# A change to a kernel

A Trainium2 kernel in raw Bass. Each change is traced through the code before it is run; then its result is given, and at the end why.

## The inputs

From the reference program:

~~~python
D_MODEL = 1024
BATCH = 1
SEQ = 256
DEPTH = 2
CHUNK = 64
Q_BLOCK = 128
NORM_EPS = 1e-6
N_MIXERS = 2
N_GDN_LAYERS = (DEPTH + 1) // 2
N_MLA_LAYERS = DEPTH // 2
GDN_K_HEADS = D_MODEL // 128
GDN_V_HEADS = 2 * GDN_K_HEADS
GDN_HEAD_K = 128
GDN_HEAD_V = 128
GDN_CONV = 4
GDN_KEY_DIM = GDN_K_HEADS * GDN_HEAD_K
GDN_VAL_DIM = GDN_V_HEADS * GDN_HEAD_V
GDN_CONV_DIM = 2 * GDN_KEY_DIM + GDN_VAL_DIM
GDN_IN_DIM = GDN_CONV_DIM + GDN_VAL_DIM + 2 * GDN_V_HEADS
MLA_HEADS = D_MODEL // 128
MLA_Q_RANK = 3 * D_MODEL // 8
MLA_KV_RANK = D_MODEL // 4
MLA_NOPE = 128
MLA_ROPE = 64
MLA_V = 128
MLA_IN_DIM = MLA_Q_RANK + MLA_KV_RANK + MLA_ROPE
ROPE_BASE = 10000.0
D_FF = -(-8 * D_MODEL // (3 * 256)) * 256
HEAD_DIM = 64
ROPE_THETA = 10000.0
BLOCK = 128
NEG_INF = -1e30
DA_HEADS = D_MODEL // (2 * HEAD_DIM)
DA_QK = DA_HEADS * 2 * HEAD_DIM
DA_V = DA_HEADS * 2 * HEAD_DIM
WINDOW = 128
SW_HEADS = D_MODEL // HEAD_DIM
SW_KV_HEADS = 4
SW_GROUP = SW_HEADS // SW_KV_HEADS
def setup_inputs(seed=0):
    out = dict(first_inputs(seed))
    for name, value in second_inputs(seed + 1).items():
        if name != "x":
            out[name + "_2"] = value
    return out
def setup_inputs(seed=0):
    import zlib
    import numpy as np
    out = dict(_drawn_inputs(seed))
    spreads = {}
    factors = {'gdn_out_norm': 2.866,
     'mla_q_norm': 8.0,
     'mla_kv_norm': 6.503,
     'ffn_norm_2': 3.323,
     'da_q_norm_2': 5.159,
     'da_k_norm_2': 5.117,
     'da_subln_2': 3.762,
     'kv_norm_2': 8.0,
     'k_norm_2': 8.0,
     'sw_q_norm_2': 8.0,
     'sw_sinks_2': 24.132}
    for name, (base, spread) in spreads.items():
        noise = np.random.default_rng([zlib.crc32(name.encode()), seed]).standard_normal(out[name].shape)
        drawn = base * np.exp(spread * noise) if base else spread * noise
        out[name] = __import__('jax').numpy.asarray(drawn.astype(out[name].dtype))
    for name, factor in factors.items():
        out[name] = (out[name] * factor).astype(out[name].dtype)
    return out
~~~

## The kernel

This version passes the check below. Parts that the changes do not touch are left out, as marked.

~~~python
from contextlib import ExitStack
import math
import concourse.bass as bass
from concourse import mybir
F32 = mybir.dt.float32
F32R = mybir.dt.float32r
I32 = mybir.dt.int32
BF16 = mybir.dt.bfloat16
ALU = mybir.AluOpType
ACT = mybir.ActivationFunctionType
AX_X = mybir.AxisListType.X
P = 128
SEQ = 256
T = SEQ // P
# ... lines 15 to 25 left out
TAPS = 4
GH = 4
GROUPS = VH // GH
GA = GH // 2
# ... lines 30 to 65 left out
for _name, _cols in [("ident", P), ("cum", P), ("ones", P), ("incl", P), ("level", LEVELS * P),
# ... lines 67 to 72 left out
for _name, _cols in [("ident", P), ("cum", P), ("ones", P), ("incl", P), ("level", 2 * P),
# ... lines 74 to 77 left out
class Signals:
    def __init__(self, sem):
# ... lines 80 to 96 left out
        self.hi = sem("hi")
        self.ffn_hi = sem("ffn_hi")
        self.ffn_prod = sem("ffn_prod")
        self.ffn_mm = sem("ffn_mm")
        self.ffn_tp = sem("ffn_tp")
# ... lines 102 to 123 left out
        self.ffn_sg = sem("ffn_sg")
        self.ffn_act = sem("ffn_act")
# ... lines 126 to 219 left out
class Rounds:
    def __init__(self, sem, name, rounds, scale, masks, dv, by=None):
        self.rounds, self.scale, self.masks, self.dv, self.by = rounds, scale, masks, dv, by
# ... lines 223 to 245 left out
def program(nc, a, out):
    with ExitStack() as ctx:
# ... lines 248 to 252 left out
        psum = ctx.enter_context(nc.psum_tensor("psum", [P, 8 * HALF], F32))
        B = [psum[:, i * HALF:(i + 1) * HALF] for i in range(8)]
# ... lines 255 to 262 left out
        work = sb("work", 11648)
# ... lines 264 to 276 left out
        def view(region, at, *shape):
            n = 1
            for d in shape:
                n *= d
            flat = region[:, at:at + n]
            names = "abcd"[:len(shape)]
            if len(shape) == 1:
                return flat
            return flat.rearrange(f"p ({' '.join(names)}) -> p {' '.join(names)}",
                                  **{c: d for c, d in zip(names[1:], shape[1:])})
# ... lines 287 to 289 left out
        ident, ones = const("ident"), const("ones")
# ... lines 291 to 304 left out
        ssq_y, rs, rs_x, rs_y = cell(T), cell(T), cell(T), cell(T)
        newton = [cell(16) for _ in range(2)]
        w_ready = [sem(f"w_ready{n}") for n in range(RING)]
        pieces = []
        def add(items):
            first = len(pieces)
            pieces.extend(items)
            return first
        def piece(w, k0, k, c0, n):
            assert k * n <= SLOT
            return k, n, w[k0 * P:(k0 + k) * P, c0:c0 + n].rearrange("(k p) n -> p k n", p=P)
        def quarters(w, cols):
            return [piece(w, 2 * r, 2, c0, n) for c0, n in cols for r in range(4)]
        def gate_and_up(w, r, c):
# ... lines 319 to 324 stand in the diff
            first = add([gate_and_up(wgu, r, c) for c in range(GU) for r in range(4)])
            return FeedForward(f, first, add_projection(wd, FT))
        def of_width(n, cols):
            return [(c * cols, cols) for c in range(n)]
        a_ba = add([piece(a["gdn_w_in"], 0, KC, QKV + VAL, 2 * VH)])
        def channel(i):
            g, j = divmod(i, GROUP_TILES)
            return (KH + GA * g + j, GA * g + j - GA, 2 * KH + GH * g + j - 2 * GA)[min(j // GA, 2)]
        tile_piece, z_piece = {}, {g: [] for g in range(GROUPS)}
        def add_tiles(first, past):
            for i in range(first, past):
# ... lines 336 to 356 left out
        a_kvup = add([piece(a["mla_w_kv_up"], k, 1, c * 1024, 1024) for c in range(2) for k in range(KVR // P)])
        a_qup = add([piece(a["mla_w_q_up"], k, 1, c * 768, 768) for c in range(2) for k in range(QR // P)])
        a_lout = add_projection(a["mla_w_out"], LH)
        ffns.append(add_ffn(1, a["ffn_w_gate_up"][1], a["ffn_w_down"][1]))
        a_da = add(quarters(a["da_w_qkv"], of_width(6, HALF)))
        a_dout = add_projection(a["da_w_o"], 8)
        ffns.append(add_ffn(2, a["w_gate_up_2"][0], a["w_down_2"][0]))
        a_kv = add(quarters(a["w_kv"], of_width(1, HALF)))
        a_swq = add(quarters(a["sw_w_q"], of_width(2, HALF)))
        a_sout = add_projection(a["sw_w_o"], 8)
        ffns.append(add_ffn(3, a["w_gate_up_2"][1], a["w_down_2"][1]))
# ... lines 368 to 374 stand in the diff
        qkvT = view(arena, 0, GROUPS, GROUP_TILES, SEQ)
        gd_z = [view(arena, 8192 + 2048 * (g % 2), T, GH * GD) for g in range(GROUPS)]
        gd_o = [view(arena, 9216 + 2048 * (g % 2), T, GH * GD) for g in range(GROUPS)]
        gd_oT = view(parts, 0, GROUPS, 2, GH, SEQ)
        cw = convw[:, :].rearrange("p (k t) -> p k t", k=TAPS)
        w_at = [0]
        def take(*shape):
            n = 1
            for d in shape:
                n *= d
            v = view(work, w_at[0], *shape)
# ... lines 386 to 393 left out
        og_junk = view(work, w_at[0] - 2 * GH * GD, T, GH, GD)
# ... lines 395 to 413 left out
        def scratch_of(name):
            flat = nc.dram_tensor(name, (T * GH + 1, PER_MATRIX), F32, kind="Internal").ap()
# ... lines 416 to 449 left out
        l_squares = view(work, 2048, T, QR + KVR)
        l_qrT = view(work, 7936, LH // 2, SEQ)
        lss, lat_rs = cell(2 * T), cell(2 * T)
        at_o = view(work, 0, T, D)
        at_oT = view(parts, 0, 2, 8, SEQ)
        at_s = view(work, 5632, 2, 2, 3 * P)
        at_pT = view(work, 7168, 2, 3 * P)
        at_maps = view(work, 4096, T, 2, P)
        nmax, esum, erecs = ([cell(4).rearrange("p (t j) -> p t j", t=T) for _ in range(2)] for _ in range(3))
        esink = [cell(4).rearrange("p (t j) -> p t j", t=T) for _ in range(4)]
        scratch = view(work, 6400, 4096)
        qk_sq = view(work, 6400, 2, T, HALF)
        rot = view(work, 8448, 4, T, HALF // 2)
# ... lines 463 to 472 left out
        sw_squares = view(work, 2048, 3, T, HALF)
# ... lines 474 to 479 left out
        zeros = view(work, 4096, P)
        posf = cell(4)
        rotary = view(work, 11264, 3, 2 * T, 32)
# ... lines 483 to 506 left out
        TURN = {k: n for n, k in enumerate(sorted(NORM_GAINS)[1:])}
        GAINED = {k: n for n, k in enumerate(k for k in TURN if k != 7)}
# ... lines 509 to 525 left out
        def pairs(flat):
            return flat.rearrange("p (q n) -> p q n", q=2)
# ... lines 528 to 533 left out
        def split_high(act, n):
# ... lines 535 to 539 left out
            if n in WEIGHT_GAINS:
                for q, row in enumerate(WEIGHT_GAINS[n]):
                    half = slice(q * HALF, (q + 1) * HALF)
                    last = nc.scalar.activation(piece_slot(w_high, n)[:, half], piece_slot(ring, n)[:, half], ACT.Copy,
                                                scale=gains[:, row:row + 1])
# ... lines 545 to 547 left out
        def split_low(dve, n):
# ... lines 549 to 551 left out
            if n in WEIGHT_GAINS:
                for q, row in enumerate(WEIGHT_GAINS[n]):
                    half = slice(q * HALF, (q + 1) * HALF)
                    last = nc.vector.scalar_tensor_tensor(piece_slot(w_low, n)[:, half], piece_slot(ring, n)[:, half], gains[:, row:row + 1],
                                                          piece_slot(w_high, n)[:, half].bitcast(F32), ALU.mult, ALU.subtract)
                last.then_inc(s.w_lo, 1)
                return
            nc.vector.tensor_tensor(piece_slot(w_low, n), piece_slot(ring, n), piece_slot(w_high, n).bitcast(F32),
                                    ALU.subtract).then_inc(s.w_lo, 1)
# ... lines 561 to 576 left out
        def fill_bank(pe, call, n):
            bank = B[call.banks[n % len(call.banks)]]
            if n >= len(call.banks):
                emptied(pe, call.base + n - len(call.banks))
            for src, col in call.fills[n][0]:
                rows, cols = src.shape[0], src.shape[1]
                last = nc.tensor.transpose(bank[0:cols, col:col + rows], src, ident[0:rows, 0:rows])
# ... lines 584 to 589 left out
        def empty_bank(eng, call, n, odd):
            outs = call.fills[n][1]
            g = call.base + n
            bank = B[call.banks[n % len(call.banks)]]
            if call.splits >= 0:
                if odd:
                    eng.wait_ge(s.tp_psum, g + 1)
                    for dst, col, n_cols, by in outs:
                        last = nc.scalar.activation(dst[:, 0, :], bank[:, col:col + n_cols], ACT.Copy,
                                                    scale=1.0 if by is None else by)
                    last.then_inc(s.hi, 1)
                else:
                    eng.wait_ge(s.hi, call.splits + n + 1)
                    for dst, col, n_cols, by in outs:
                        last = nc.vector.scalar_tensor_tensor(dst[:, 1, :], bank[:, col:col + n_cols],
                                                              1.0 if by is None else by, dst[:, 0, :].bitcast(F32),
                                                              ALU.mult, ALU.subtract)
# ... lines 607 to 611 left out
            for dst, col, n_cols, by in outs:
                src = bank[:, col:col + n_cols]
# ... lines 614 to 651 left out
        def outputs_of(A, bank=6):
            wide = A.dv + 1
            both_t = psum[:, bank * HALF:(bank + 2) * HALF].rearrange("p (t n) -> p t n", t=T)[:, :, 0:2 * wide]
# ... lines 655 to 664 left out
        sw_tables = [[tile_.rearrange("p (t n) -> p t n", t=T) for tile_ in tiles_] for tiles_ in (
            [work[:, 11264 + 64 * q:11328 + 64 * q] for q in range(4)],
            [work[:, 11520 + 64 * q:11584 + 64 * q] for q in range(2)] + [spare[:, 64 * q:64 * q + 64] for q in range(2)])]
        def rotate_gained(own, tt, src, dst, tables, steps=(0, 1, 2), read=None):
# ... lines 669 to 671 left out
            for step in steps[:]:
# ... lines 673 to 675 left out
                else:
# ... lines 677 to 679 left out
                    own(tt(o1, m[0], m[1], ALU.subtract))
                    return tt(o2, m[2], m[3], ALU.add)
        da_sq = view(work, 2048, DA_HEADS, T, P)
# ... lines 683 to 686 left out
        def rotate_maps(own, tt, at, side):
            x1, x2 = (at.rearrange("p t (h m two n) -> p t h m two n", m=2, two=2, n=32)[:, :, :, :, e, :] for e in range(2))
            m = [rot[:, q, :, :].rearrange("p t (h m n) -> p t h m n", m=2, n=32) for q in range(4)]
            for q, xx in enumerate((x1, x2, x2, x1)):
# ... lines 691 to 694 left out
            for t in range(T):
                own(tt(x1[:, t], m[0][:, t], m[1][:, t], ALU.subtract))
# ... lines 697 to 705 left out
        def rotate_chunk(own, tt, src, dst, pairs=halves_of, table=1):
            n = src.shape[2]
            c, si = (rope[:, table, f, :, :].unsqueeze(2).to_broadcast([P, T, n, 32]) for f in range(2))
            (x1, x2), (o1, o2) = pairs(src), pairs(dst)
            m = [rot[:, q, :, 0:n * 32].rearrange("p t (g n) -> p t g n", n=32) for q in range(4)]
            for q, (xx, yy) in enumerate([(x1, c), (x2, si), (x2, c), (x1, si)]):
                own(tt(m[q], xx, yy, ALU.mult))
            own.wait()
            own(tt(o1, m[0], m[1], ALU.subtract))
# ... lines 715 to 717 left out
        def _(sp):
            for t in range(T):
                sp.dma_start(x[:, t, :], a["x"][t * P:(t + 1) * P, :]).then_inc(s.x_loaded[t], 16)
            for n, (k, cols, src) in enumerate(pieces):
# ... lines 722 to 736 left out
        def _(pe):
            mm = nc.tensor.matmul
            def first_norm():
                for t in range(T):
                    pe.wait_ge(s.hn_v, t + 1)
                    for n, (ins, _) in enumerate(tp_norm0.fills):
                        for src, col in ins[t::T]:
                            last = nc.tensor.transpose(B[n][:, col:col + P], src, ident)
                        if t:
                            last.then_inc(s.tp_psum, 1)
            def turn_x(k, t):
                for h in range(2):
                    pe.wait_ge(s.x_ready, 4 * TURN[k] + 2 * t + h + 1)
                    for q in range(4):
                        f = 4 * h + q
                        last = nc.tensor.transpose(B[4 + 2 * t + h][:, q * P:(q + 1) * P], x[:, t, f * P:(f + 1) * P], ident)
# ... lines 753 to 759 left out
            def by_tokens(n0, cols, acc, free=None, src=hT, k=None, per=2, before=None, half=None):
# ... lines 761 to 777 left out
                for t in range(T):
                    if half:
                        free(t)
                    for r in range(KC // per):
# ... lines 782 to 788 left out
                        elif r == 0 and not half:
# ... lines 790 to 808 left out
            def projection(pr, src, k=None, ready=None, second=None, done=0):
                def part(n, t):
                    return projected(pr, src, n, t)
                for n in range(done, pr.pieces - TAIL):
# ... lines 813 to 834 left out
            def tile(i, first=0, past=KC):
                n = tile_piece[i]
                w = [slot[:, :].rearrange("p (k n) -> p k n", k=KC) for slot in (w_high[n % SPLIT], w_low[n % SPLIT])]
                if first == 0:
                    if i == 6:
                        pe.wait_ge(s.diff_ready, 1)
                    elif i >= 4:
                        pe.wait_ge(s.conv_done, {4: 2, 5: 2, 7: 5, 8: 6}.get(i, i - 1))
# ... lines 843 to 848 left out
            def z_quarter(g, r, tiles=range(T)):
# ... lines 850 to 852 left out
                for t in tiles:
                    if r == 0 and g == 1:
                        pe.wait_ge(s.z_silu, t + 1)
                    elif r == 0 and g:
# ... lines 857 to 870 left out
            def turned_masks():
                pe.wait_ge(s.steps_summed, 1)
                nc.tensor.transpose(B[1][:, 0:P], const("level")[:, 0:P], ident).then_inc(s.mask_psum, 1)
# ... lines 874 to 880 left out
            def turned_queries(g):
# ... lines 882 to 884 left out
                elif g:
                    pe.wait_ge(s.at_ready, g + 1)
                turned_chunks(g, 4 if g else 3, GA)
            def turned_chunks(g, bank, first):
                for t in range(T):
                    for q in range(GA):
                        last = nc.tensor.transpose(B[bank][:, (t * GA + q) * P:(t * GA + q + 1) * P],
                                                   qkvT[:, g, first + q, t * P:(t + 1) * P], ident)
# ... lines 893 to 912 left out
            def products_with(g, bank, first):
                for t in range(T):
                    for q in range(GA):
                        last = mm(B[bank][:, (t * GA + q) * P:(t * GA + q + 1) * P], qkvT[:, g, q, t * P:(t + 1) * P],
                                  qkvT[:, g, first + q, t * P:(t + 1) * P], start=True, stop=True)
                last.then_inc(s.products, 1)
            def turned_v(g):
# ... lines 920 to 925 left out
                for t in range(T):
                    for h in range(GH):
                        last = nc.tensor.transpose(B[2 + t][:, h * P:(h + 1) * P],
                                                   qkvT[:, g, 2 * GA + h, t * P:(t + 1) * P], ident)
                last.then_inc(s.v_psum, 1)
            def turned_outputs(g, bank):
# ... lines 932 to 935 left out
                for q in range(GA):
                    for e in range(2):
                        for t in range(T):
                            at = (2 * q + e) * P
                            last = nc.tensor.transpose(B[bank + q][:, e * SEQ + t * P:e * SEQ + (t + 1) * P],
                                                       gd_o[g][:, t, at:at + P], ident)
                    last.then_inc(s.og_psum, 1)
            def heads(bank, lhs, rhs, done):
                for h in range(GH):
                    last = mm(B[bank][:, h * P:(h + 1) * P], lhs(h), rhs(h), start=True, stop=True)
                last.then_inc(done, 1)
            def each_head(g, t, lhs, rhs, of_bank, done):
                for h in range(GH):
                    last = mm(of_bank(B[t])[:, h], lhs[:, t, h, :], rhs(t, h), start=True, stop=True)
                last.then_inc(done, 1)
# ... lines 951 to 958 left out
            def first_order(g):
                pe.wait_ge(s.inverse_loaded, 16 * (g + 1))
                for t in range(T):
                    pe.wait_ge(s.p_ready, g_tile(g, t))
                    each_head(g, t, g_x, lambda t, h: later_blocks(g_y[:, t, h, :], 1), lambda bank: packed(bank, 1), s.q_psum)
            def second_order(g):
                for t in range(T):
                    pe.wait_ge(s.less_ready, g_tile(g, t))
                    each_head(g, t, g_x, lambda t, h: later_blocks(g_y[:, t, h, :], 2), lambda bank: packed(bank, 2), s.w_psum)
            def third_order(g):
                for t in range(T):
                    pe.wait_ge(s.w_ready, g_tile(g, t))
                    each_head(g, t, g_x, lambda t, h: g_w(t)[:, h, :], lambda bank: packed(bank, 2), s.r_psum)
# ... lines 972 to 1015 left out
            def group_0():
# ... lines 1017 to 1039 left out
                for _ in range(26):
                    mm(B[5][:, 0:P], ident, ident, start=True, stop=True)
# ... lines 1042 to 1088 left out
                z_quarter(3, 1)
                z_quarter(3, 2)
                z_quarter(3, 3)
                output_piece(0)
                inverted(2, lambda n: turned_outputs(1, 2) if n == 2 else output_half(1 + n // 3, n % 3))
                recurred(2, lambda n: output_half(2 + (n + 1) // 2, (n + 1) % 2))
            def group_3():
                output_half(4, 1)
                turned_v(3)
                output_piece(5)
                inverted(3, lambda n: turned_outputs(2, 2) if n == 2 else output_half(6 + n // 3, n % 3))
# ... lines 1100 to 1105 stand in the diff
                    w = landed(pe, F.gu + 4 * c + r)
                    for j in range(2):
                        f = 2 * r + j
# ... lines 1109 to 1119 stand in the diff
                        if r % 2 == 0:
                            turned_in(k, t, r // 2)
                        last = part(0, r, t)
                        if t:
                            last.then_inc(s.piece_used, 1)
                        elif r == 0:
                            turn_x(k, 1)
                    if t == 0:
                        last.then_inc(s.ffn_mm, 1)
                for c in range(1, GU):
# ... lines 1130 to 1147 stand in the diff
                    u = i % 2
                    for t in range(T):
                        for n in range(len(q(i, 0, t))):
                            for j in range(2):
                                mm(B[2 * u + j][:, keys_of(t)], q(i, j, t)[n], k(i, j, t)[n], start=(n == 0), stop=False)
                        for j in range(2):
                            tiles_ = [(kt, A.masks[1 if kt == t else 0]) for kt in range(t + 1)]
                            tiles_ = [(kt, shade) for kt, shade in tiles_ if shade is not None]
                            for n, (kt, shade) in enumerate(tiles_):
                                last = mm(B[2 * u + j][:, (t + kt) * P:(t + kt + 1) * P], ident_b, shade, start=False,
                                          stop=(n == len(tiles_) - 1))
                    last.then_inc(A.scores, 1)
                return scores
            def attention(A, q, k, v, outs=None, ready=None, first_in=None, late=((2, 0), (3, 2)), beside=None, again=None, second=None,
                          begun=False, first_values=None):
                scores = round_scores(A, q, k)
                def turned_maps(i):
                    for j in range(2):
                        pe.wait_ge(A.exps, i * 2 + j + 1)
                        for n in range(3):
                            last = nc.tensor.transpose(B[4 + j][:, n * P:(n + 1) * P], at_s[:, i % 2, j, n * P:(n + 1) * P], ident)
                        last.then_inc(A.pT_psum, 1)
                def values(i):
# ... lines 1171 to 1174 left out
                    elif i and to:
# ... lines 1176 to 1196 left out
                for i in range(A.rounds):
# ... lines 1198 to 1205 left out
                    elif outs and i == A.rounds - 1:
# ... lines 1207 to 1228 left out
            nc.tensor.transpose(B[4][:, 0:N_GAINS], work[0:N_GAINS, 0:P], ident[0:N_GAINS, 0:N_GAINS]).then_inc(s.table_psum, 1)
            nc.tensor.transpose(B[5][:, 0:P], work[:, P:2 * P], ident).then_inc(s.table_psum, 1)
# ... lines 1231 to 1236 left out
            for t in range(T):
                last = nc.tensor.transpose(B[1][:, t * 2 * VH:(t + 1) * 2 * VH], ba_rows[0:2 * VH, t * P:(t + 1) * P],
                                           ident[0:2 * VH, 0:2 * VH])
# ... lines 1240 to 1267 left out
            projection(a_gout, outputs, 1, outputs_in, done=9)
            ffn(ffns[0], 1, 2)
            def turned_latents(to, first, tiles, done):
                pe.wait_ge(s.latn_ready, done)
                for t in range(T):
                    for n in range(tiles):
                        last = nc.tensor.transpose(B[4 + n // 2][:, (n % 2) * SEQ + t * P:(n % 2) * SEQ + (t + 1) * P],
                                                   l_cat[:, t, first + n * P:first + (n + 1) * P], ident)
                    if to:
                        last = nc.tensor.transpose(B[5][:, t * P:(t + 1) * P], l_kr2[:, t, :, :].rearrange("p a n -> p (a n)"), ident)
# ... lines 1278 to 1351 left out
            def turned_in_time(c):
                def before(r):
                    n = {(4, 0): 0, (4, 2): 2, (5, 0): 4}.get((c, r))
# ... lines 1355 to 1383 left out
            def queries_turned(t, r):
# ... lines 1385 to 1388 left out
                elif (t, r) == (1, 2):
# ... lines 1390 to 1392 left out
                elif (t, r) == (1, 3):
# ... lines 1394 to 1424 left out
        def _(act):
# ... lines 1426 to 1459 left out
            def projection(pr, k, done=0):
                end = pr.first + pr.pieces
                for n in range(pr.first + done, end - 3):
# ... lines 1463 to 1467 left out
                    square_sums(k, 0)
                split_high(act, end - 2 + SPLIT)
                split_high(act, end - 1 + SPLIT)
                if k:
                    turned_high(k, 1)
                    square_sums(k, 1)
            def ffn(F, k, after=None):
                at = F.f * GU * T
                def gate(c):
                    for t in range(T):
                        if t == 0:
# ... lines 1479 to 1489 stand in the diff
                    if c == 1:
                        scaled_in(k)
                    if c:
# ... lines 1493 to 1500 stand in the diff
                projection(F.down, after, 2)
            def attention(A, sink=False, beside=None, behind_exps=None):
                for i in range(A.rounds):
                    u = i % 2
                    act.wait_ge(A.max, i + 1)
                    if sink:
                        f(esink[i % 4], esink[i % 4], ACT.Exp)
                    for j in range(2):
                        for t in range(T):
                            scale = A.scale if A.by is None else A.by[:, t, 2 * i + j:2 * i + j + 1]
                            last = f(at_s[:, u, j, keys_of(t)], B[2 * u + j][:, keys_of(t)], ACT.Exp, scale=scale,
# ... lines 1512 to 1521 left out
            act.dma_start(work[0:N_GAINS, 0:P], a["gain_rows"]).then_inc(s.rows_loaded, 16)
            act.dma_start(work[:, P:2 * P], a["gdn_conv_w"].rearrange("k (t n) -> (k t) n", n=P)).then_inc(s.rows_loaded, 16)
# ... lines 1524 to 1537 left out
            def rope_angles():
                act.wait_ge(s.angles, 1)
                for n, src in enumerate((turn_, ang)):
# ... lines 1541 to 1543 left out
            def tap(i):
# ... lines 1545 to 1547 left out
                f(cv[:, i % 4, :], tile_bank(i), ACT.Copy,
                  scale=cw[:, TAPS - 1, channel(i):channel(i) + 1]).then_inc(s.tap_done, 1)
# ... lines 1550 to 1554 left out
            def silu(pair):
                act.wait_ge(s.conv_done, 2 * pair + 2)
                g, j = divmod(2 * pair, GROUP_TILES)
                f(qkvT[:, g, j:j + 2, :], cv[:, 2 * pair % 4:2 * pair % 4 + 2, :], ACT.Silu).then_inc(s.silu_done, 1)
# ... lines 1559 to 1575 left out
            def gate_diff(g):
# ... lines 1577 to 1579 left out
                for t in range(T):
                    for h in range(GH):
                        n = g * GH + h
                        last = f(g_p[:, t, h, :], B[(4 if g else 0) + t][:, h * P:(h + 1) * P], ACT.Relu, scale=-1.0,
                                 bias=gcum[:, t, n:n + 1])
                last.then_inc(s.diff_ready, 1)
            def gate_exp(g):
                act.wait_ge(s.diff_ready, g + 1)
                f(both(g_p), both(g_p), ACT.Exp, scale=-1.0).then_inc(s.dexp_ready, 1)
            def copy_v(g):
                act.wait_ge(s.v_psum, g + 1)
                act.wait_ge(s.scales_ready, g + 1)
                for t in range(T):
                    for q in range(GA):
                        f(g_vt[:, t, 2 * q:2 * q + 2, :].rearrange("p h n -> p (h n)"), B[2 + t][:, q * SEQ:(q + 1) * SEQ], ACT.Copy,
                          scale=k_len[g % 2][:, t * GA + q:t * GA + q + 1]).then_inc(s.vt_ready, 1)
# ... lines 1596 to 1599 left out
            def z_silu(g):
                used(act, z_piece[g][3])
                for t in range(T):
                    if g > 1:
                        act.wait_ge(s.og_ready, g - 1)
                    f(gd_z[g][:, t, :], B[t][:, :], ACT.Silu).then_inc(s.z_silu, 1)
# ... lines 1606 to 1612 left out
            def outputs_high(g, bank):
                for q in range(GA):
                    act.wait_ge(s.og_psum, GA * g + q + 1)
                    f(gd_oT[:, g, 0, 2 * q:2 * q + 2, :], pairs(B[bank + q][:, :]), ACT.Copy,
                      scale=gain("gdn_out_norm", 0)).then_inc(s.og_hi, 1)
# ... lines 1618 to 1624 left out
            own(f(tmp32[1], tmp32[1], ACT.Exp, scale=-1.0))
            f(tmp32[2], ba[:, :, 0:VH], ACT.Exp, scale=-1.0)
# ... lines 1627 to 1771 left out
            def lengths(bank, first, cols, at):
                for t in range(T):
                    last = f(l_squares[:, t, first:first + cols], B[bank + t][:, 0:cols], ACT.Square, scale=rs[:, t:t + 1],
                             accum_out=lss[:, at + t:at + t + 1])
                last.then_inc(s.lss_done, 1)
            def normed(bank, first, cols, at, done):
                act.wait_ge(s.lss_ready, done)
                for t in range(T):
                    last = f(l_cat[:, t, first:first + cols], B[bank + t][:, 0:cols], ACT.Copy, scale=lat_rs[:, at + t:at + t + 1])
                last.then_inc(s.latn_ready, 1)
            def latents_high(tiles, done):
                act.wait_ge(s.latT_psum, done)
                for dst, bank, at, by in tiles:
                    last = f(dst[:, 0, :], B[bank][:, at:at + SEQ], ACT.Copy, scale=by)
# ... lines 1786 to 1800 left out
            for t in range(T):
                last = f(l_cat[:, t, QR + KVR:LAT], B[t][:, KVR:KVR + ROPE], ACT.Copy, scale=rs[:, t:t + 1])
# ... lines 1803 to 1832 left out
            def squared(c, bank, cols, before):
                if c >= 2:
                    act.wait_ge(s.hss_inv, before + c - 1)
                for t in range(T):
                    f(qk_sq[:, c % 2, t, 0:cols], bank(t)[:, 0:cols], ACT.Square, scale=rs[:, t:t + 1])
            def root(done, c):
                act.wait_ge(s.hss_inv, done + 1)
                f(chunk_stat(c, 8), chunk_stat(c, 8), ACT.Sqrt).then_inc(s.hss_ready, 1)
            for n in range(24):
# ... lines 1842 to 1856 left out
                for t in range(T):
                    dst = groups(d_qk[:, :, c * HALF:(c + 1) * HALF], P)[:, t] if c < 4 else d_v[:, t, 4 * c - 16:4 * c - 12, 0:P]
                    f(dst, quads(banks[t][:, :]), ACT.Copy, scale=rs[:, t:t + 1]).then_inc(s.da_copied, 1)
# ... lines 1860 to 1868 left out
            def behind_exps(i):
                if i == 0:
                    empty_bank(act, tp_dq, 7, 1)
                elif 2 <= i < 7:
# ... lines 1873 to 1881 left out
            def queries_out(c, t):
                f(w_q[:, t, c * HALF:(c + 1) * HALF], B[5 if c and t else (2 * c + t + 2) % 4][:, :], ACT.Copy, scale=rs[:, t:t + 1]).then_inc(s.sw_copied, 1)
            def query_squares(c, t):
                f(sw_squares[:, c, t, :], w_q[:, t, c * HALF:(c + 1) * HALF], ACT.Square).then_inc(s.sw_sq, 1)
            for n in range(8):
                split_high(act, a_kv + n + SPLIT)
                if n == 3:
                    scaled_in(7)
                    used(act, a_kv + 3)
                    for t in range(T):
                        f(sw_squares[:, 2, t, 0:256], B[t][:, 0:256], ACT.Square, scale=rs[:, t:t + 1]).then_inc(s.sw_sq, 1)
                    for t in range(T):
                        f(w_k[:, t, :, :].rearrange("p h n -> p (h n)"), B[t][:, 0:256], ACT.Copy, scale=rs[:, t:t + 1])
                        f(w_v[:, t, :, 0:HD], quads(B[t][:, 256:512]), ACT.Copy, scale=rs[:, t:t + 1]).then_inc(s.sw_copied, 1)
                elif n == 7:
# ... lines 1897 to 1916 left out
            def beside_round(i):
                if i == 2:
                    empty_bank(act, tp_sq, 5, 1)
                elif 3 <= i < 7:
# ... lines 1921 to 1926 left out
        def _(dve):
# ... lines 1928 to 1939 left out
            def residual(pr, t, done):
# ... lines 1941 to 1944 left out
                for h in range(2):
                    at = x[:, t, h * HALF:(h + 1) * HALF]
                    last = tt(at, B[4 + 2 * t + h][:, :], at, ALU.add)
                    if done == s.x_ready:
                        last.then_inc(done, 1)
                if done != s.x_ready:
                    last.then_inc(done, 1)
# ... lines 1952 to 1964 left out
            def low_half(k, t, h):
                dve.wait_ge(s.h_hi, 4 * TURN[k] + 2 * t + h + 1)
                turned_x = xg[:, t, h, :] if k in GAINED else B[4 + 2 * t + h][:, :]
                tt(turned_tiles(hT, 1, t, h), quads(turned_x), turned_tiles(hT, 0, t, h).bitcast(F32),
                   ALU.subtract).then_inc(s.h_lo, 1)
# ... lines 1970 to 1984 left out
            def inverse_roots(k):
# ... lines 1986 to 1988 left out
                if k != 5:
                    root_of(rs, ssq).then_inc(s.rs_done, 1)
# ... lines 1991 to 2001 left out
                tt(rs, rs_x, rs_y, ALU.mult).then_inc(s.rs_done, 1)
# ... lines 2003 to 2005 left out
            def projection(pr, k, done=0):
                end = pr.first + pr.pieces
                for n in range(pr.first + done, end - 4):
# ... lines 2009 to 2027 left out
                    if k == 5:
                        final_gains(0)
                    low_half(k, 1, 1)
                else:
                    split_low(dve, end - 1 + SPLIT)
                    turned_low(k, 1)
                if k == 5:
                    final_gains(1)
                inverse_roots(k)
            def ffn(F, k, after=None):
                at = F.f * GU * T
# ... lines 2039 to 2059 stand in the diff
                projection(F.down, after, 2)
            def attention(A, write, sink=False, turned=None, beside=None, between=None, ended=None, after_maxima=None, first_turned=None,
                          finished_first=()):
                if first_turned is None:
                    first_turned = A.rounds - 1
                def maxima(i):
                    u = i % 2
                    dve.wait_ge(A.scores, i + 1)
                    for t in range(T):
                        own(v.reduce_max(nmax[u][:, t, :], score_banks(u)[:, :, keys_of(t)], AX_X))
                    own.wait()
                    if not sink:
                        ts(nmax[u], nmax[u], -A.scale, None, ALU.mult).then_inc(A.max, 1)
# ... lines 2073 to 2078 left out
                    own(tt(esink[i % 4], each, nmax[u], ALU.subtract))
# ... lines 2080 to 2093 left out
                for i in range(A.rounds):
# ... lines 2095 to 2100 left out
                    elif turned and i == first_turned:
# ... lines 2102 to 2124 left out
            def rotate(x1, x2, o1, o2, table, t, n):
# ... lines 2126 to 2128 left out
                for q, (xx, yy) in enumerate([(x1, c), (x2, si), (x2, c), (x1, si)]):
                    own(tt(m[q], xx, yy, ALU.mult))
                own.wait()
                own(tt(o1, m[0], m[1], ALU.subtract))
# ... lines 2133 to 2157 left out
            def conv(i):
                n = channel(i)
                bank, c = tile_bank(i), cv[:, i % 4, :]
                dve.wait_ge(s.tap_done, i + 1)
                for lag in range(1, TAPS):
                    last = stt(c[:, lag:SEQ], bank[:, 0:SEQ - lag], cw[:, TAPS - 1 - lag, n:n + 1], c[:, lag:SEQ], ALU.mult, ALU.add)
# ... lines 2164 to 2252 left out
            def outputs_low(g, bank):
                for q in range(GA):
                    dve.wait_ge(s.og_hi, GA * g + q + 1)
                    hi, lo = (gd_oT[:, g, b, 2 * q:2 * q + 2, :] for b in range(2))
                    stt(lo, pairs(B[bank + q][:, :]), gain("gdn_out_norm", 0), hi.bitcast(F32), ALU.mult, ALU.subtract).then_inc(s.og_lo, 1)
# ... lines 2258 to 2273 left out
            own(tt(lam[:, 2:3], lam[:, 1:2], lam[:, 0:1], ALU.subtract))
# ... lines 2275 to 2288 left out
            tt(ed0, B[4][:, T * VH:T * VH + VH], gcum[:, 0, :], ALU.subtract).then_inc(s.gcum_ready, 1)
# ... lines 2290 to 2353 left out
            def first_out(g):
                dve.wait_ge(s.o_psum, g * 2 + 1)
                dve.wait_ge(s.scales_ready, g + 1)
                tt(pairs(gd_o[g][:, 0, :]), pairs(B[2][:, :]), query_lengths(g)[0], ALU.mult)
            def second_out(g):
# ... lines 2359 to 2362 left out
                tt(pairs(gd_o[g][:, 1, :]), pairs(g_r.rearrange("p h n -> p (h n)")), query_lengths(g)[1], ALU.mult).then_inc(s.g_end, 1)
# ... lines 2364 to 2475 left out
            def latent_roots(at, cols, done):
                dve.wait_ge(s.lss_done, done)
# ... lines 2478 to 2481 left out
                tt(lat_rs[:, at:at + T], lat_rs[:, at:at + T], rs, ALU.mult).then_inc(s.lss_ready, 1)
            def latents_low(tiles, done):
                dve.wait_ge(s.lat_hi, done)
                for dst, bank, at, by in tiles:
                    last = stt(dst[:, 1, :], B[bank][:, at:at + SEQ], by, dst[:, 0, :].bitcast(F32), ALU.mult, ALU.subtract)
# ... lines 2487 to 2534 left out
            for n in range(24):
# ... lines 2536 to 2545 left out
                elif n % 4 == 1 and 1 <= c <= 4:
                    own(scaled(c - 1, da_chunks[c - 1], 8, 0))
                elif n % 4 == 2 and 1 <= c <= 4:
# ... lines 2549 to 2571 left out
            def between_rounds(i):
                if i == 0:
                    empty_bank(dve, tp_dq, 6, 0)
                elif i == 1:
                    split_low(dve, a_da + 23 + SPLIT)
                elif i == 5:
# ... lines 2578 to 2622 left out
            for n in range(8):
# ... lines 2624 to 2627 left out
                elif n == 7:
# ... lines 2629 to 2644 left out
            def later_queries(i):
# ... lines 2646 to 2650 left out
                elif i == 1:
# ... lines 2652 to 2654 left out
                elif i == 2:
                    empty_bank(dve, tp_sq, 4, 0)
                    query_roots(1)
                elif i < 5:
                    split_low(dve, a_kv + 5 + i + SPLIT)
                elif i > 5:
# ... lines 2661 to 2667 left out
        def _(pool):
# ... lines 2669 to 2776 left out
            copy(ident_b, ident)
# ... lines 2778 to 2782 left out
            pool.wait_ge(s.ffn_act, 4)
            for side, name in enumerate(("da_q_norm_2", "da_k_norm_2")):
                g1, g2 = (vector(name).rearrange("p (m two n) -> p m two n", m=2, two=2)[:, :, e, :].unsqueeze(1).to_broadcast([P, T, 2, 32])
                          for e in range(2))
                for q, (by, angle) in enumerate(((g1, 0), (g2, 1), (g2, 0), (g1, 1))):
                    last = tt(da_tables[:, side, q, :, :, :], rope[:, 1, angle, :, :].unsqueeze(2).to_broadcast([P, T, 2, 32]), by, ALU.mult)
            last.then_inc(s.tables_made, 1)
            def roped(chunks, gains_, before):
                for c, gain_ in enumerate(gains_):
# ... lines 2792 to 2799 left out
            for side, name in enumerate(("k_norm_2", "sw_q_norm_2")):
                g1, g2 = (vector(name)[:, 32 * e:32 * e + 32].unsqueeze(1).to_broadcast([P, T, 32]) for e in range(2))
                for q, (by, angle) in enumerate(((g1, 0), (g2, 1), (g2, 0), (g1, 1))):
# ... lines 2803 to 2807 left out
def constants():
# ... lines 2809 to 2812 left out
        at, cols = CONST[name]
        out[:, at:at + cols] = value
    put("ident", np.eye(P))
# ... lines 2816 to 2851 left out
~~~

## The check

Each version is built for the chip and then run in the instruction-level simulator with its race detector on. The run must end, and the outputs must be finite and agree with the reference within bounds. A version can fail by a data race, a semaphore race, a deadlock, NaN or inf, wrong values, a read of memory that it has not written, or a refusal by the build. The simulator fills memory that was never written with NaN and refuses most reads of bytes that still belong to an earlier tile.

## Change 1, to the kernel above

~~~diff
--- before.py
+++ after.py
@@ -319,6 +319,16 @@
             halves = w.rearrange("(k p) (m n) -> p k m n", p=P, m=2)
             return 2, HALF, halves[:, 2 * r:2 * r + 2, :, c * 256:(c + 1) * 256]
         GU = FT // 2
+        PAIRS = GU // 2
+        UNITS = T * (PAIRS + 1)
+        TURNED = {4: (0, 1), 8: (2, 3), 10: (4,)}
+        EMPTIED = {4: (0,), 6: (1,), 8: (2,), 9: (3,), 10: (4,), 11: (5,)}
+        def hidden_of(m):
+            return range(2 * m, min(2 * m + 2, GU))
+        def hidden_bank(m, t):
+            return B[(4, 6, 4, 6, 6, 0)[m] + t][:, 0:256 * len(hidden_of(m))]
+        def hidden_at(m, b, t):
+            return aT[:, b, 4 * m:4 * m + 2 * len(hidden_of(m)), t * P:(t + 1) * P]
         def add_projection(w, nk):
             return Projection(add([piece(w, k, 1, 0, D) for k in range(nk)]), nk)
         def add_ffn(f, wgu, wd):
@@ -368,7 +378,7 @@
         PROJECTIONS = [pr.first for pr in (a_gout, ffns[0].down, a_lout, ffns[1].down, a_dout, ffns[2].down, a_sout,
                                            ffns[3].down)]
         aT = view(parts, 0, 2, FT, SEQ)
-        sg = view(work, 0, 2, T, 256)
+        sg = view(work, 7168, 4, T, 256)
         xg = view(work, 1024, T, 2, HALF)
         xy = view(work, 3072, T, D)
         junk, junk_y = view(work, 5120, D), view(work, 6144, D)
@@ -1100,6 +1110,7 @@
                 recurred(3, lambda n: None if n == 3 else output_half(7 + (n + 1) // 2, (n + 1) % 2))
             def ffn(F, k, after=None):
                 at = F.f * GU * T
+                unit = F.f * UNITS
                 def bank(c, t):
                     return B[2 * (c % 2) + t]
                 def part(c, r, t):
@@ -1109,11 +1120,15 @@
                         last = mm3(bank(c, t)[:, :], [hT[:, b, f, t * P:(t + 1) * P] for b in range(2)],
                                    [w[b][:, j, :] for b in range(2)], f == 0, f == KC - 1)
                     return last
-                def turn_hidden(c):
+                def turn_hidden(m):
+                    if m >= 2:
+                        pe.wait_ge(s.ffn_act, unit + 2 * m - (0 if m == 4 else 2))
                     for t in range(T):
-                        pe.wait_ge(s.ffn_prod, at + 2 * c + t + 1)
-                        for q in range(2):
-                            last = nc.tensor.transpose(bank(c, t)[:, q * P:(q + 1) * P], sg[:, c % 2, t, q * P:(q + 1) * P], ident)
+                        for n, c in enumerate(hidden_of(m)):
+                            pe.wait_ge(s.ffn_prod, at + 2 * c + t + 1)
+                            for q in range(2):
+                                last = nc.tensor.transpose(hidden_bank(m, t)[:, (2 * n + q) * P:(2 * n + q + 1) * P],
+                                                           sg[:, c % 4, t, q * P:(q + 1) * P], ident)
                         last.then_inc(s.ffn_tp, 1)
                 for t in range(T):
                     for r in range(4):
@@ -1130,18 +1145,21 @@
                     for r in range(4):
                         for t in range(T):
                             if r == 0 and c >= 2:
-                                pe.wait_ge(s.ffn_act, at + 2 * (c - 2) + t + 1)
+                                pe.wait_ge(s.ffn_prod, at + 2 * (c - 2) + t + 1)
                             last = part(c, r, t)
                             if r == 3 and t == 0:
                                 last.then_inc(s.ffn_mm, 1)
                         last.then_inc(s.piece_used, 1)
                         if r == 1:
-                            turn_hidden(c - 1)
+                            for m in TURNED.get(c, ()):
+                                turn_hidden(m)
                 def hidden_in(n):
-                    if n == 2:
-                        turn_hidden(GU - 1)
-                    if n % 2 == 0:
-                        pe.wait_ge(s.ffn_act, at + n + 2)
+                    if n == 0:
+                        pe.wait_ge(s.ffn_act, unit + 2 * PAIRS)
+                    elif n == 2:
+                        turn_hidden(PAIRS)
+                    elif n == 4 * PAIRS:
+                        pe.wait_ge(s.ffn_act, unit + UNITS)
                 projection(F.down, turned(aT), after, hidden_in)
             def round_scores(A, q, k):
                 def scores(i):
@@ -1479,11 +1497,11 @@
                             act.wait_ge(s.ffn_mm, F.f * GU + c + 1)
                         else:
                             used(act, F.gu + 4 * c + 3)
-                        f(sg[:, c % 2, t, :], B[2 * (c % 2) + t][:, 0:256], ACT.Silu, scale=rs[:, t:t + 1]).then_inc(s.ffn_sg, 1)
-                def high(c):
+                        f(sg[:, c % 4, t, :], B[2 * (c % 2) + t][:, 0:256], ACT.Silu, scale=rs[:, t:t + 1]).then_inc(s.ffn_sg, 1)
+                def high(m):
                     for t in range(T):
-                        act.wait_ge(s.ffn_tp, at + 2 * c + t + 1)
-                        f(aT[:, 0, 2 * c:2 * c + 2, t * P:(t + 1) * P], pairs(B[2 * (c % 2) + t][:, 0:256]),
+                        act.wait_ge(s.ffn_tp, F.f * UNITS + 2 * m + t + 1)
+                        f(hidden_at(m, 0, t), hidden_bank(m, t).rearrange("p (f n) -> p f n", n=P),
                           ACT.Copy).then_inc(s.ffn_hi, 1)
                 for c in range(GU + 1):
                     first = F.gu + 4 * c
@@ -1493,8 +1511,8 @@
                         gate(c - 1)
                     split_high(act, first + SPLIT)
                     split_high(act, first + 1 + SPLIT)
-                    if c:
-                        high(c - 1)
+                    for m in EMPTIED.get(c, ()):
+                        high(m)
                     if c < GU:
                         split_high(act, first + 2 + SPLIT)
                         split_high(act, first + 3 + SPLIT)
@@ -2039,21 +2057,21 @@
                 def product(c):
                     for t in range(T):
                         dve.wait_ge(s.ffn_sg, at + 2 * c + t + 1)
-                        g = sg[:, c % 2, t, :]
+                        g = sg[:, c % 4, t, :]
                         stt(g, B[2 * (c % 2) + t][:, 256:512], rs[:, t:t + 1], g, ALU.mult, ALU.mult).then_inc(s.ffn_prod, 1)
-                def low(c):
+                def low(m):
                     for t in range(T):
-                        dve.wait_ge(s.ffn_hi, at + 2 * c + t + 1)
-                        hi, lo = (aT[:, b, 2 * c:2 * c + 2, t * P:(t + 1) * P] for b in range(2))
-                        tt(lo, pairs(B[2 * (c % 2) + t][:, 0:256]), hi.bitcast(F32), ALU.subtract).then_inc(s.ffn_act, 1)
+                        dve.wait_ge(s.ffn_hi, F.f * UNITS + 2 * m + t + 1)
+                        hi, lo = (hidden_at(m, b, t) for b in range(2))
+                        tt(lo, hidden_bank(m, t).rearrange("p (f n) -> p f n", n=P), hi.bitcast(F32), ALU.subtract).then_inc(s.ffn_act, 1)
                 for c in range(GU + 1):
                     first = F.gu + 4 * c
                     if c:
                         product(c - 1)
                     split_low(dve, first + SPLIT)
                     split_low(dve, first + 1 + SPLIT)
-                    if c:
-                        low(c - 1)
+                    for m in EMPTIED.get(c, ()):
+                        low(m)
                     if c < GU:
                         split_low(dve, first + 2 + SPLIT)
                         split_low(dve, first + 3 + SPLIT)
~~~

### Trace

1. Hunks in order.
   - 319: adds `PAIRS`, `UNITS`, `TURNED`, `EMPTIED`, `hidden_of`, `hidden_bank` (PSUM banks 4-7, 0, 1) and `hidden_at` (slices of `aT`).
   - 368: `sg` moves from work 0 with two slots to work 7168 with four slots.
   - 1100, 1109: PE gets `unit`, and `turn_hidden(m)` handles chunk pairs.
   - 1130: the bank reuse wait becomes `ffn_prod`; turns come from `TURNED`; `hidden_in` has new waits.
   - 1479, 1493: ACT `gate` uses `c % 4`, and `high(m)` follows `EMPTIED`.
   - 2039: DVE `product` uses `c % 4`, and `low(m)` follows `EMPTIED`.

2. Constants. `D_FF` is 11*256 = 2816, so FT = 22, GU = 11, PAIRS = 5 and UNITS = 12. Units m = 0..4 hold chunks (0,1) to (8,9), and unit 5 holds chunk 10. `hidden_at` for m = 4 covers f 16:20 and for m = 5 covers 20:22, inside 22. The bank slice is 512 columns, or 256 for m = 5, rearranged to [P,4,128] or [P,2,128]. Both match `hidden_at`, and each slice lies in one bank. `aT` is defined after the helper but before any call. Operands stay fp32 PSUM reads into SBUF, with one PSUM input per DVE instruction, which the Trainium skill's PSUM page allows.

3. Semaphore counts. `turn_hidden` increments `ffn_tp` once per t, so 2 per unit and 12 per FFN. `high` waits for `F.f * UNITS + 2 * m + t + 1` and increments `ffn_hi` once per t; `low` waits with the same formula and increments `ffn_act`. For F.f = 1, m = 0, t = 0 the value is 13, one past the first FFN's 12. `ffn_sg` and `ffn_prod` keep 22 per FFN, and `at` still counts them. Each has one incrementing engine, in program order, on completion. One printed wait elsewhere is `pool.wait_ge(s.ffn_act, 4)`: 4 now means units 0 and 1, which is reached, and later than before. Other uses in left-out lines cannot be checked.

4. Does `gate` overwrite an `sg` slot still to be transposed? `gate(c)` runs on ACT in iteration c+1 and overwrites chunk c-4.
   - `gate(4)` and `gate(5)` run in iterations 5 and 6, overwriting chunks 0 and 1 (unit 0). `high(0)` in iteration 4 has waited for `ffn_tp` 2.
   - `gate(6)` and `gate(7)`, in iterations 7 and 8, need unit 1; `high(1)` ran in iteration 6.
   - `gate(8)` and `gate(9)`, in 9 and 10, need unit 2; `high(2)` ran in 8.
   - `gate(10)`, in 11, needs chunk 6 of unit 3; `high(3)` ran in 9.

   The `act.wait_ge(s.ffn_tp, ...)` lines thus close every trip. The DVE product's in-place write follows `ffn_sg`, and each transpose follows `ffn_prod` for its own chunk and t.

5. Are gate/up banks reused too soon? Chunk c writes `B[2 * (c % 2) + t]`. At c = 2 PE waits for `at + t + 1`, the product of chunk 0, tile t. That product read columns 256:512 and itself waited for `ffn_sg`, so ACT's read of 0:256 is over. Hidden data no longer lives in these banks, so dropping the `ffn_act` wait loses nothing. The last trip, c = 10, waits for the products of chunk 8 likewise.

6. Hidden banks.
   - m = 0 and 1 use 4,5 and 6,7 with no `ffn_act` wait. Those banks held turned x, read to make the halves of `hT`; `turned_in(k, t, r // 2)` stands before every part of chunk 0, but its body is left out. Moreover, products of chunks 1 and 3 are awaited, so all of c = 0 is long past. `low_half` reads such a bank and increments `h_lo`, which that chunk's operands need.
   - m = 2 waits for unit+2, which is `low(0)`, the last reader of 4,5.
   - m = 3 waits for unit+4, which is `low(1)`.
   - m = 4 reuses 6,7 and waits for unit+8, which is `low(3)`. The special case `0 if m == 4` supplies exactly that.
   - m = 5 uses 0,1, last held by chunk 10. Its `ffn_prod` waits, at+21 for t = 0 and at+22 for t = 1, come before each transpose.

   ACT and DVE within a bank are ordered by `ffn_hi`, and t = 0 and t = 1 use different banks, so no collision arises between `high` and `low`.

7. Does a transpose disturb an open accumulation? At c = 4 after r = 1, banks 0,1 are open while transposes go to 4-7. At c = 8 and 10 it is the same. In `hidden_in(2)` the down projection is open in 4-7, as `residual` reads `B[4 + 2 * t + h]`, and unit 5 goes to 0,1. The zero region is per bank, so nothing is cleared.

8. Down projection start. Piece 0 will write banks 4-7. `hidden_in(0)` waits for unit+10, so `low(4)` and everything before it on DVE are finished: banks 4-7 are free and `aT` f 0..19 is written. Pieces 20 and 21 need unit 5; n = 20 equals `4 * PAIRS`, and the wait is unit+12. How the projection's tail calls `ready` is left out, but the removed code hung the same chunk's wait on the same n = 20.

9. Deadlock.
   - PE at c = 4, r = 1 waits for product 3. ACT runs `gate(3)` in iteration 4 before any split there, and DVE runs `product(3)` first. Chunk 3 is complete on PE, so both go on. Their next two splits need slots of pieces first and first+1, both marked used before the turn (`piece_used` after r = 0 and r = 1). `high(0)` and `low(0)` then find the turn issued.
   - At c = 8, unit 2 needs `low(0)` from iteration 4 and unit 3 needs `low(1)` from iteration 6; product 7 opens iteration 8.
   - At c = 10, unit 4 needs `low(3)` from iteration 9, and product 9 opens iteration 10. Iteration 9's `high(3)` was turned at c = 8.
   - `hidden_in(0)` needs `low(4)` in iteration 10, behind splits whose slots c = 10, r = 0, 1 released.
   - In iteration 11 the splits need down pieces 0 and 1 used; `turn_hidden(5)` comes at n = 2, after them. `product(10)` comes before those splits.

   No cycle appears.

10. Is work 7168..9216 free? During an FFN `xg` ends at 3072, `xy` at 5120, `junk` at 6144 and `junk_y` at 7168, exactly where `sg` begins. `at_pT` (7168..7936), `l_qrT` (7936..8960), `qk_sq`, `rot` and `scratch` belong to attention phases. Their readers feed the projection before the FFN, and `gate(0)` follows matmuls on the `hT` made from its result. Afterwards, the last `sg` read, at n = 2 of the down projection, precedes the next layer. `da_tables` is written by Pool during the first FFN and its place is left out. It holds 1024 columns that must survive the MLA phase and be read beside `rot`; `l_qrT` and `rot` printed over 7936..10496 leave no such room in the new `sg` range unless it starts before 7936, where `at_pT` and `qk_sq` lie. An overlap there is therefore unlikely.

11. Weighing. No fault was found. The riskiest new access is the transposes of unit 4 into banks 6,7, closed by `pe.wait_ge(s.ffn_act, unit + 2 * m - (0 if m == 4 else 2))`; next is the four-slot `sg`, closed by `high`'s `ffn_tp` waits. What remains open is left-out users of work 7168..9216 or of the recounted semaphores. The forecast is that the version will pass.

Verdict before the run: it passes the check (chance of passing: 86 in 100).

### Result

The version passed the check. It also gave the right result on a Trainium2 chip.

## Why change 1 passed

A near version failed with a data race:

~~~text
PsumBankConflict: PSUM bank conflict (core 0): Activation READ(psum) and the earlier PE WRITE(psum) both use PSUM bank 4, partitions 0-31, and nothing orders them: the earlier instruction is PE instruction #1885 and engine Activation is only synchronized with PE instructions through #1883.
Prior Instruction I-3255 :  PE Matmult out=[dt.float32@psum_set+2432:[[4096, 128], [1, 128]]] in=[dt.float32@consts_set:[[1952, 128], [1, 128]], dt.float32@work_set+7552:[[11648, 128], [1, 128]]] start_tensor_calc=True stop_tensor_calc=True is_transpose=True tile_size=(128, 128) tile_position=(0, 0)  update:S[ffn_tp]++1
[cut]
~~~

From that version to this one (the hunks that bear on the fault; 5 others are left out):

~~~diff
--- before.py
+++ after.py
@@ -320,10 +320,14 @@
             return 2, HALF, halves[:, 2 * r:2 * r + 2, :, c * 256:(c + 1) * 256]
         GU = FT // 2
-        TURNS = {4: range(0, 4), 8: range(4, 8), 10: range(8, 10)}
-        EMPTIED = {4: (0,), 5: (1,), 6: (2,), 7: (3,), 8: (4, 5), 9: (6, 7), 10: (8, 9), 11: (10,)}
-        def hidden_turned(c, t):
-            if c == GU - 1:
-                return B[2 * (c % 2) + t][:, 0:256]
-            return B[4 + c % 4 if c < 8 else c - 2][:, t * 256:(t + 1) * 256]
+        PAIRS = GU // 2
+        UNITS = T * (PAIRS + 1)
+        TURNED = {4: (0, 1), 8: (2, 3), 10: (4,)}
+        EMPTIED = {4: (0,), 6: (1,), 8: (2,), 9: (3,), 10: (4,), 11: (5,)}
+        def hidden_of(m):
+            return range(2 * m, min(2 * m + 2, GU))
+        def hidden_bank(m, t):
+            return B[(4, 6, 4, 6, 6, 0)[m] + t][:, 0:256 * len(hidden_of(m))]
+        def hidden_at(m, b, t):
+            return aT[:, b, 4 * m:4 * m + 2 * len(hidden_of(m)), t * P:(t + 1) * P]
         def add_projection(w, nk):
             return Projection(add([piece(w, k, 1, 0, D) for k in range(nk)]), nk)
@@ -1116,19 +1121,14 @@
                                    [w[b][:, j, :] for b in range(2)], f == 0, f == KC - 1)
                     return last
-                def turn_hidden(c):
+                def turn_hidden(m):
+                    if m >= 2:
+                        pe.wait_ge(s.ffn_act, unit + 2 * m - (0 if m == 4 else 2))
                     for t in range(T):
-                        pe.wait_ge(s.ffn_prod, at + 2 * c + t + 1)
-                        for q in range(2):
-                            last = nc.tensor.transpose(hidden_turned(c, t)[:, q * P:(q + 1) * P], sg[:, c % 4, t, q * P:(q + 1) * P], ident)
+                        for n, c in enumerate(hidden_of(m)):
+                            pe.wait_ge(s.ffn_prod, at + 2 * c + t + 1)
+                            for q in range(2):
+                                last = nc.tensor.transpose(hidden_bank(m, t)[:, (2 * n + q) * P:(2 * n + q + 1) * P],
+                                                           sg[:, c % 4, t, q * P:(q + 1) * P], ident)
                         last.then_inc(s.ffn_tp, 1)
-                def turn_several(c):
-                    if c not in TURNS:
-                        return
-                    if c == 8:
-                        pe.wait_ge(s.ffn_act, at + 8)
-                    elif c == 10:
-                        pe.wait_ge(s.ffn_act, at + 16)
-                    for done in TURNS[c]:
-                        turn_hidden(done)
                 for t in range(T):
                     for r in range(4):
@@ -1498,8 +1499,8 @@
                             used(act, F.gu + 4 * c + 3)
                         f(sg[:, c % 4, t, :], B[2 * (c % 2) + t][:, 0:256], ACT.Silu, scale=rs[:, t:t + 1]).then_inc(s.ffn_sg, 1)
-                def high(c):
+                def high(m):
                     for t in range(T):
-                        act.wait_ge(s.ffn_tp, at + 2 * c + t + 1)
-                        f(aT[:, 0, 2 * c:2 * c + 2, t * P:(t + 1) * P], pairs(hidden_turned(c, t)),
+                        act.wait_ge(s.ffn_tp, F.f * UNITS + 2 * m + t + 1)
+                        f(hidden_at(m, 0, t), hidden_bank(m, t).rearrange("p (f n) -> p f n", n=P),
                           ACT.Copy).then_inc(s.ffn_hi, 1)
                 for c in range(GU + 1):
~~~

The risk is ScalarE reading a hidden bank while TensorE still transposes into it. The PSUM skill page states the rule: two engines, reads included, must not be in one bank and quadrant at once, whatever the columns.

The near version's `hidden_turned` put both tiles of every chunk but the last in one bank, at `t * 256:(t + 1) * 256`, while `ffn_tp` rose once per tile. `high(0)` for t = 0 waits for only the first increment, so it could read bank 4 while t = 1 was being transposed there. The message fits: work 7552 is 7168 + 256 + 128, slot 0 of `sg` (chunk 0, or chunk 4, which has the same slot and bank), t = 1, q = 1, and PSUM 2432 is 2048 + 384, the same half of bank 4. Activation was synchronized through #1883, likely t = 0's last transpose, and the conflicting write is #1885. The reader is likely `high(0)`, t = 0; the message gives only its engine.

This version uses `B[(4, 6, 4, 6, 6, 0)[m] + t]`, so each tile has its own bank. `last.then_inc(s.ffn_tp, 1)` follows all of the unit's chunks for that tile, so the count `high` awaits covers every transpose of that unit into the bank it reads. `low` follows `ffn_hi`, and `turn_hidden`'s `ffn_act` waits guard reuse of banks 4 to 7.

The trace in hindsight. The forecast was right. Step 6 comes nearest: "t = 0 and t = 1 use different banks". It used this only for `high` against `low`; no step asked whether TensorE still writes the bank `high` reads, the near version's fault. Step 11 ranked bank reuse first instead.

Step 5 is false in "Hidden data no longer lives in these banks": unit 5 lies in `B[0]` and `B[1]`, as step 6 says. Step 6 is false in "`low_half` reads such a bank" as a general statement: for `k in GAINED` it reads `xg`.

Steps 3, 6, 8 and 10 leaned on left-out lines; step 10's place for `da_tables` was a guess. The pass settles those doubts for the checked run, not where the table lies.

To carry over. When hidden results move to shared PSUM banks, check that the semaphore count a reader awaits covers the other engine's writes to the whole bank and quadrant, not only to the columns it reads.
